# A change to a kernel

A Trainium2 kernel in Tile for eight cores. Each change is traced through the code before it is run; then its result is given, and at the end why.

## The inputs

From the reference program:

~~~python
D_MODEL = 1024
BATCH = 1
SEQ = 512
DEPTH = 2
N_MEM = 256
ROPE_THETA = 500000.0
EPS = 1e-6
BLOCK = 128
NEG = -1e30
MLA_HEADS = 8
MLA_NOPE = 64
MLA_ROPE = 32
MLA_V = 64
MLA_Q_LORA = 256
MLA_KV_LORA = 128
ML_HEADS = 4
ML_DK = 64
ML_DV = 64
ML_CONV = 4
ML_CHUNK = 128
SW_HEADS = 4
SW_HD = 64
SW_ROT = SW_HD // 4
SW_CONFIGS = ((128, 1), (512, 4), (2048, 16))
X_HEADS = 4
X_HD = D_MODEL // X_HEADS
D_FF = 256 * (-(-(8 * D_MODEL) // (3 * 256)))
MLA_W = MLA_HEADS * MLA_V
ML_W = ML_HEADS * ML_DV
SW_W = SW_HEADS * SW_HD
D_MIX = MLA_W + ML_W + SW_W
IN_SIZES = (MLA_Q_LORA, MLA_KV_LORA, MLA_ROPE,
            ML_HEADS * ML_DK, ML_HEADS * ML_DK, ML_W, ML_W, ML_HEADS, ML_HEADS,
            SW_W, SW_W, SW_W)
D_IN = sum(IN_SIZES)
kernel_name = "hybrid_mla_mlstm_dilated_swa_trunk"
_drawn_inputs = setup_float32
def setup_float32(seed: int = 0) -> dict:
    key = jax.random.key(0)
    ks = list(jax.random.split(key, 32))
    f32 = jnp.float32
    def w(shape, fan_in):
        return jax.random.normal(ks.pop(), shape, f32) * fan_in ** -0.5
    def gain(shape):
        return 1.0 + 0.02 * jax.random.normal(ks.pop(), shape, f32)
    def bias(shape, scale=0.01):
        return scale * jax.random.normal(ks.pop(), shape, f32)
    return {
        "x": jax.random.normal(ks.pop(), (BATCH, SEQ, D_MODEL), f32),
        "mem": jax.random.normal(ks.pop(), (BATCH, N_MEM, D_MODEL), f32),
        "w_in": w((DEPTH, D_MODEL, D_IN), D_MODEL),
        "mla_q_norm": gain((DEPTH, MLA_Q_LORA)),
        "mla_w_uq": w((DEPTH, MLA_Q_LORA, MLA_HEADS * (MLA_NOPE + MLA_ROPE)), MLA_Q_LORA),
        "mla_kv_norm": gain((DEPTH, MLA_KV_LORA)),
        "mla_w_ukv": w((DEPTH, MLA_KV_LORA, MLA_HEADS * (MLA_NOPE + MLA_V)), MLA_KV_LORA),
        "ml_conv_w": w((DEPTH, ML_CONV, 2 * ML_HEADS * ML_DK), ML_CONV),
        "ml_conv_b": bias((DEPTH, 2 * ML_HEADS * ML_DK)),
        "ml_b_i": bias((DEPTH, ML_HEADS), 0.1),
        "ml_b_f": jnp.linspace(3.0, 6.0, ML_HEADS, dtype=f32)[None, :] + bias((DEPTH, ML_HEADS)),
        "w_out": w((DEPTH, D_MIX, D_MODEL), D_MIX),
        "x_w_q": w((DEPTH, D_MODEL, D_MODEL), D_MODEL),
        "x_w_kv": w((DEPTH, D_MODEL, 2 * D_MODEL), D_MODEL),
        "x_w_o": w((DEPTH, D_MODEL, D_MODEL), D_MODEL),
        "w_gate_up": w((DEPTH, D_MODEL, 2 * D_FF), D_MODEL),
        "w_down": w((DEPTH, D_FF, D_MODEL), D_FF),
        "norm_mix_pre": gain((DEPTH, D_MODEL)),
        "norm_mix_post": gain((DEPTH, D_MODEL)),
        "norm_mem": gain((DEPTH, D_MODEL)),
        "norm_x_pre": gain((DEPTH, D_MODEL)),
        "norm_x_post": gain((DEPTH, D_MODEL)),
        "norm_ffn_pre": gain((DEPTH, D_MODEL)),
        "norm_ffn_post": gain((DEPTH, D_MODEL)),
    }
def setup_float32(seed=0):
    import zlib
    import numpy as np
    out = dict(_drawn_inputs(seed))
    spreads = {}
    factors = {'mla_q_norm': 4.307,
     'mla_kv_norm': 2.897,
     'ml_b_i': 3.158,
     'norm_x_pre': 3.219,
     'norm_x_post': 3.007,
     'norm_ffn_pre': 2.696,
     'norm_ffn_post': 3.547,
     'ml_conv_b': 4.594}
    for name, (base, spread) in spreads.items():
        noise = np.random.default_rng([zlib.crc32(name.encode()), seed]).standard_normal(out[name].shape)
        drawn = base * np.exp(spread * noise) if base else spread * noise
        out[name] = __import__('jax').numpy.asarray(drawn.astype(out[name].dtype))
    for name, factor in factors.items():
        out[name] = (out[name] * factor).astype(out[name].dtype)
    return out
def setup_inputs():
    return {k: jnp.asarray(v).astype(jnp.bfloat16) for k, v in setup_float32(0).items()}
~~~

## The kernel

This version passes the check below. Parts that the changes do not touch are left out, as marked.

~~~python
import numpy as np
import ml_dtypes
from concourse import mybir
import concourse.bass as bass
from concourse.libnrt import ArmIdentity
from concourse.kernels.custom_comms.operand import get_peer_info
BF = mybir.dt.bfloat16
F32 = mybir.dt.float32
HF = mybir.dt.float16
AF = mybir.ActivationFunctionType
OP = mybir.AluOpType
AX = mybir.AxisListType
G8 = [list(range(8))]
EPS = 1e-6
NEG = -1e30
DFF = 2816
HC = DFF // 8
def input_shard_spec():
    m = ("core_a", "core_b", "hbm")
    return {"x": (None, m, None), "w_down": (None, m, None)}
def _tables():
    f32 = np.float32
    tok = np.arange(512, dtype=f32)
    def rope(d):
        inv = (500000.0 ** (-np.arange(0, d, 2, dtype=f32) / d)).astype(f32)
        ang = tok[:, None] * inv[None, :]
        return np.cos(ang).astype(f32).T, np.sin(ang).astype(f32).T
# ... lines 28 to 31 left out
    for c in range(8):
# ... lines 33 to 39 left out
        C = np.concatenate([cs[:, t], cs[:, t]], 0)
        S = np.concatenate([-ss[:, t], ss[:, t]], 0)
        sq = np.ones((128, 64), f32)
        sq[0:16] = C
        sk = sq.copy()
        sq[64:80], sq[80:96], sq[96:112] = S, C, S
        sk[64:80], sk[80:96], sk[96:112] = C, S, S
# ... lines 47 to 75 left out
def kernel(tc, ins, outs):
# ... lines 77 to 82 left out
    V, A, P, Q, S = nc.vector, nc.scalar, nc.tensor, nc.gpsimd, nc.sync
    def coll(out_ap, in_ap, **kw):
        with tc.collective(replica_groups=G8, shared_outs=[out_ap], sems=1) as cc:
            (s,) = cc.sems
            inc = cc.remote_dma_broadcast_einops(out_ap, in_ap, remote_sem=s, **kw)
            cc.wait_inc(s, inc, acquire=[out_ap])
    from contextlib import ExitStack
    with ExitStack() as st:
        ET = mybir.EngineType
        st.enter_context(tc.manual_schedule(engines={ET.SP, ET.PE, ET.DVE, ET.Activation, ET.Pool}))
        cp = st.enter_context(tc.sbuf_pool(name="const", bufs=1))
        wp = st.enter_context(tc.sbuf_pool(name="w", bufs=1))
        ap = st.enter_context(tc.sbuf_pool(name="act", bufs=1))
        sp = st.enter_context(tc.sbuf_pool(name="small", bufs=1))
        pp = st.enter_context(tc.psum_pool(name="ps", bufs=6))
        def ps(name, dt=F32, shape=(128, 512)):
            return pp.tile(list(shape), dt, tag="b", name=name)
        def psl(name, dt=F32, shape=(128, 512)):
            return pp.tile(list(shape), dt, tag="L", bufs=2, name=name)
        pid_s = S.partition_id()
        par_s = pid_s % 2
        pid_v = V.partition_id()
        A_par_ml_q = (Q.partition_id() // 4) * (-1) + 1
        b_v = pid_v // 4
        junk = cp.tile([1, 64], HF, name="gatejunk")
        ngate = []
        def gate(ap_):
            i = len(ngate)
            ngate.append(i)
            S.dma_start(out=junk[0:1, 2 * i:2 * i + 2], in_=ap_)
        win_t = {}
        def load_win(l, part):
            if l not in win_t:
                win_t[l] = (wp.tile([128, 8, 2216], BF, tag="win", name=f"win{l}"),
                            wp.tile([128, 2, 8, 128], BF, tag="wuq", name=f"wuq{l}"),
                            wp.tile([128, 1024], BF, tag="wukv", name=f"wukv{l}"))
# ... lines 119 to 128 left out
        xn = ap.tile([64, 1024], BF, tag="th", name="xn")
        S.dma_start(out=xn[:], in_=ins["x"][0])
        com = cp.tile([128, 1216], BF, name="com")
        A.dma_start(out=com[:, 0:192], in_=cc_d[:, 0:192])
        ident = com[:, 0:128]
        sel64 = com[:, 128:192]
        mn_ext = com[:, 192:704].rearrange("p (j s) -> p j s", j=4)
        mt_ext = com[:, 704:1216].rearrange("p (j s) -> p j s", j=4)
        gnat = cp.tile([128, 128], BF, name="gnat")
        V.memset(gnat[:], 0.0)
        gnatA = cp.tile([32, 128], BF, name="gnatA")
        V.memset(gnatA[:], 0.0)
        A.dma_start(out=gnatA[0:16, :], in_=ins["norm_mix_pre"].rearrange("l (k p) -> (l k) p", p=128))
        A.dma_start(out=gnatA[16:20, :], in_=ins["mla_q_norm"].rearrange("l (k p) -> (l k) p", p=128))
        A.dma_start(out=gnatA[20:22, :], in_=ins["mla_kv_norm"][:, :])
        A.preload_act_table_set("natural_log_exp_and_others")
        vecs = ["norm_mix_pre", "norm_mix_post", "norm_mem", "norm_x_pre", "norm_x_post", "norm_ffn_pre", "norm_ffn_post"]
        def load_gnat():
            for i, n in enumerate(vecs):
                if i:
                    S.dma_start(out=gnat[16 * i:16 * i + 16, :], in_=ins[n].rearrange("l (k p) -> (l k) p", p=128))
        memx = wp.tile([128, 2, 2, 1024], BF, tag="wo", name="memx")
# ... lines 151 to 154 left out
        cf = cp.tile([128, 192], F32, name="cf")
        cbt = cp.tile([128, 1536], BF, name="cbt")
        S.dma_start(out=cf[:], in_=cf_d[bass.ds(pid_s, 1)].rearrange("o p c -> (o p) c"))
# ... lines 158 to 161 left out
        S.dma_start(out=cbt[:, 1024:1536], in_=cb_d[bass.ds(pid_s, 1), :, 1024:1536].rearrange("o p c -> (o p) c"))
        S.dma_start(out=com[:, 192:1216], in_=cc_d[:, 192:1216])
# ... lines 164 to 168 left out
        identh = cp.tile([128, 128], HF, name="identh")
        V.tensor_copy(identh[:], ident)
        ident125 = cp.tile([128, 128], BF, name="ident125")
        V.tensor_scalar(out=ident125[:], in0=ident, scalar1=1.25, scalar2=None, op0=OP.mult)
        gb, cvw, cvb, cws = [], [], [], []
        hv = Q.partition_id() % 4
        for l in range(2):
            g = cp.tile([8, 1], BF, name=f"gb{l}")
            Q.dma_start(out=g[0:4, :], in_=ins["ml_b_i"][l:l + 1, :].rearrange("o h -> h o"))
            Q.dma_start(out=g[4:8, :], in_=ins["ml_b_f"][l:l + 1, :].rearrange("o h -> h o"))
            cw = cp.tile([128, 4], BF, name=f"cw{l}")
            with nc.allow_non_contiguous_dma(reason="tiny"):
                for q in range(2):
                    Q.dma_start(out=cw[64 * q:64 * q + 64, :],
                                in_=ins["ml_conv_w"][l, :, bass.ds(hv * 64 + 256 * q, 64)].rearrange("t c -> c t"))
            cb0 = cp.tile([1, 128], BF, name=f"cb0{l}")
# ... lines 185 to 187 left out
            gf = cp.tile([8, 1], F32, name=f"gbf{l}")
            gb.append(gf)
            dg = cp.tile([128, 4, 128], BF, name=f"cdg{l}")
            cvw.append(dg)
            cws.append((g, cw))
        def small_prep(l):
            g, cw = cws[l]
            cwf = cp.tile([128, 4], F32, name=f"cwf{l}")
            V.tensor_copy(cwf[:], cw[:])
            for t in range(4):
                V.tensor_scalar(out=cvw[l][:, t, :], in0=ident, scalar1=cwf[:, t:t + 1], scalar2=None, op0=OP.mult)
        def gb_prep(l):
            V.tensor_copy(gb[l][:], cws[l][0][:])
        def load_kv(l):
            w = wp.tile([128, 8, 256], BF, tag=("xo", "xq")[l], name=f"wkv{l}")
            src = ins["x_w_kv"][l].rearrange("(k p) c -> p k c", p=128)
            for h in range(2):
                for k in range(0, 8, 4):
                    S.dma_start(out=w[:, k:k + 4, 128 * h:128 * h + 128], in_=src[:, k:k + 4, bass.ds(pid_s * 128 + 1024 * h, 128)])
            return w
        def load_wo(l):
            wo = wp.tile([128, 8, 1024], BF, tag="wo", name=f"wo{l}")
            src = ins["w_out"][l]
            for h in range(4):
                S.dma_start(out=wo[0:64, 2 * h:2 * h + 2, :], in_=src[128 * h:128 * h + 128, :].rearrange("(r p) c -> p r c", p=64))
            for h in range(4):
                o = par_s * (-256 if h < 2 else 256) + (768 if h < 2 else 512) + 128 * (h % 2)
                S.dma_start(out=wo[64:128, 2 * h:2 * h + 2, :], in_=src[bass.ds(o, 128), :].rearrange("(r p) c -> p r c", p=64))
            return wo
        def load_sq(l, n, tag):
            xq = wp.tile([128, 8, 1024], BF, tag=tag, name=f"{tag}{l}")
            src = ins[n][l].rearrange("(k p) c -> p k c", p=128)
            def part(a, b, n=1):
                for h in range(a, b, n):
                    S.dma_start(out=xq[:, h:h + n, :], in_=src[:, h:h + n, :])
            return xq, part
        def load_ffn(l):
            gu = wp.tile([128, 8, 2, HC], BF, tag="wo", name=f"gu{l}")
            src = ins["w_gate_up"][l].rearrange("(k p) c -> p k c", p=128)
            for h in range(2):
                for k in range(0, 8, 4):
                    S.dma_start(out=gu[:, k:k + 4, h, :], in_=src[:, k:k + 4, bass.ds(pid_s * HC + DFF * h, HC)])
            wd = wp.tile([128, 3, 1024], BF, tag="wd", name=f"wd{l}")
            def ld_wd():
                for k in range(2):
                    S.dma_start(out=wd[:, k, :], in_=ins["w_down"][l, 128 * k:128 * k + 128, :])
                S.dma_start(out=wd[0:96, 2, :], in_=ins["w_down"][l, 256:352, :])
            return gu, wd, ld_wd
        ones = cp.tile([128, 128], BF, name="ones")
        V.memset(ones[:], 1.0)
        o1024 = cp.tile([128, 128], BF, name="o1024")
        V.memset(o1024[:], 1.0 / 1024)
        o256 = cp.tile([128, 128], BF, name="o256")
        V.memset(o256[:], 1.0 / 256)
        o128 = cp.tile([128, 128], BF, name="o128")
        V.memset(o128[:], 1.0 / 128)
        onesf = cp.tile([128, 512], BF, name="onesf")
        Q.memset(onesf[:], 1.0)
        Vm = ap.tile([128, 4, 128], HF, name="Vm")
        Q.memset(Vm[:], 1.0)
        Vs = ap.tile([128, 4, 128], HF, name="Vs")
        Q.memset(Vs[:], 1.0)
        Vl = ap.tile([128, 4, 128], HF, name="Vl")
        Q.memset(Vl[:], 0.125)
        onef32 = cp.tile([1, 1], F32, name="onef32")
        V.memset(onef32[:], 1.0)
        zh = cp.tile([40, 2, 64], HF, name="zh")
        V.memset(zh[:], 0.0)
        MA = ap.tile([128, 8, 3, 64], HF, name="MA")
        Q.memset(MA[:], 0.0)
        MC = ap.tile([128, 8, 2, 64], HF, name="MC")
        Q.memset(MC[:], 0.0)
        MB = ap.tile([128, 8, 3, 64], HF, name="MB")
        Q.memset(MB[:], 0.0)
        xt = ap.tile([128, 8, 64], F32, name="xt0")
        xp = ps("xp", BF, (128, 8, 64))
        for k in range(8):
            P.transpose(xp[:, k, :], xn[:, k * 128:(k + 1) * 128], ident[0:64, 0:64])
        V.tensor_copy(xt[:], xp[:])
        gcol = cp.tile([128, 128], F32, name="gcol")
        gpa = ps("gpa", BF, (128, 32))
        P.transpose(gpa[:], gnatA[:], ident[0:32, 0:32])
        gcolA = cp.tile([128, 32], F32, name="gcolA")
        V.tensor_copy(gcolA[:], gpa[:])
        def gain_prep():
            gp = ps("gp", BF, (128, 128))
            P.transpose(gp[:], gnat[:], ident)
            V.tensor_copy(gcol[:], gp[:])
            V.tensor_copy(gcol[:, 0:16], gcolA[:, 0:16])
            for i, (a, b) in enumerate(((16, 48), (64, 80), (96, 8), (24, 56), (72, 88))):
                V.tensor_tensor(out=gpp[:, i, :], in0=gcol[:, a:a + 8], in1=gcol[:, b:b + 8], op=OP.mult)
        gpp = cp.tile([128, 5, 8], F32, name="gpp")
        def gain(i, l):
            return (gcol if i else gcolA)[:, 16 * i + 8 * l:16 * i + 8 * l + 8]
        def gbc(i, l, n=64):
            return gain(i, l).unsqueeze(2).to_broadcast([128, 8, n])
        def mem_prep():
            msq = cp.tile([128, 2], F32, name="msq")
            mjunk = ap.tile([128, 2, 8, 64], BF, tag="E", name="mjunk")
            for t in range(2):
                A.activation(out=mjunk[:].rearrange("p a b c -> p (a b c)"), in_=memn[:, t, :], func=AF.Square, accum_out=msq[:, t:t + 1])
            mrs = cp.tile([128, 2], F32, name="mrs")
# ... lines 290 to 294 left out
            mT = [wp.tile([128, 8, 256], HF, tag=("wd", "mT1")[l], name=f"mT{l}") for l in range(2)]
            for k2 in range(4):
                mp = ps("mp", HF, (128, 2, 256))
                for kk in range(2):
                    for t in range(2):
                        k = 2 * k2 + kk
                        P.transpose(mp[:, kk, t * 128:(t + 1) * 128], mm[:, t, k * 128:(k + 1) * 128], identh[:])
                A.copy(out=mT[1][:, 2 * k2:2 * k2 + 2, :], in_=mp[:])
            gcolm = [cp.tile([128, 8], F32, name=f"gcolm{l}") for l in range(2)]
            def ev(l):
                V.tensor_copy(gcolm[l][:], gain(2, l))
                for k in range(0, 8, 2):
                    Q.tensor_tensor(out=mT[l][:, k:k + 2, :], in0=mT[1][:, k:k + 2, :],
                                    in1=gcolm[l][:, k:k + 2].unsqueeze(2).to_broadcast([128, 2, 256]), op=OP.mult)
            return mT, ev
        def mem_kv(l, mT):
            kvs = ap.tile([128, 512], HF, tag=("kvs", "mlk")[l], bufs=(2, 1)[l], name=f"kvs{l}")
            def k_mm():
                kp = ps("kp")
                for k in range(8):
                    P.matmul(kp[:, 0:256], lhsT=WKV[l][:, k, 0:128], rhs=mT[:, k, :], start=(k == 0), stop=(k == 7))
                return lambda: A.copy(out=kvs[:, 0:256], in_=kp[:, 0:256])
            def v_mm():
                vp = ps("vp")
                for t in range(2):
                    for k in range(8):
                        P.matmul(vp[:, t * 128:(t + 1) * 128], lhsT=mT[:, k, t * 128:(t + 1) * 128], rhs=WKV[l][:, k, 128:256],
                                 start=(k == 0), stop=(k == 7))
                return lambda: A.copy(out=kvs[:, 256:512], in_=vp[:, 0:256])
            return kvs, k_mm, v_mm
        def kv_send(l, kvs):
            KV = ap.tile([128, 8, 512], HF, tag="KV", name=f"KV{l}")
            coll(KV[:], kvs[:], repeat="R p f -> S p R f")
            return KV
        def bc(t, n):
            return t.unsqueeze(1).to_broadcast([t.shape[0], n, t.shape[1]])
        eps_t = cp.tile([128, 1], F32, name="eps")
        V.memset(eps_t[:], EPS)
        def rsqrt(o, i, b=None):
            A.activation(out=o, in_=i, func=AF.Ln, bias=eps_t[:, 0:1])
            A.activation(out=o, in_=o, func=AF.Exp, scale=-0.5, bias=0.0 if b is None else b[:, 0:1])
        c60 = cp.tile([128, 1], F32, name="c60")
        V.memset(c60[:], 60.0)
        def sigm(o, i, n=128):
            A.activation(out=o, in_=i, func=AF.Relu, bias=c60[0:n, 0:1])
            A.activation(out=o, in_=o, func=AF.Exp, scale=-1.0, bias=c60[0:n, 0:1])
            A.activation(out=o, in_=o, func=AF.Ln, bias=1.0)
            A.activation(out=o, in_=o, func=AF.Exp, scale=-1.0)
        def inv(o, i):
            A.activation(out=o, in_=i, func=AF.Ln)
            A.activation(out=o, in_=o, func=AF.Exp, scale=-1.0)
        def warm(n):
            wt = ps("warm")
            for i in range(n):
                P.matmul(wt[:], lhsT=ones[:], rhs=onesf[:], start=True, stop=True)
        def post_pre(fa, fb, x, gp, gn, gi, first_x=False, gap=None):
            if gn is not None:
                xgo = sp.tile([128, 8, 64], HF, tag="xgo", name="xgo")
                V.tensor_tensor(out=xgo[:], in0=x[:], in1=gbc(*gn), op=OP.mult)
            sq = sp.tile([128, 8, 64], BF, tag="sq", name="sq")
            yg = ap.tile([128, 8, 64], HF, tag="brep", name="yg")
            yg2 = ap.tile([128, 8, 64], HF, tag="arep", name="yg2")
# ... lines 357 to 364 left out
            for k in range(8):
                P.matmul(mp[:, 0:64], lhsT=o1024[:], rhs=sq[:, k, :], start=(k == 0), stop=(k == 7))
            after = gap() if gap else None
            rsf = sp.tile([128, 64], F32, tag="rsf", name="rsf")
            rs = sp.tile([128, 64], HF, tag="rsh", name="rsh")
            A.activation(out=rsf[:], in_=mp[:, 0:64], func=AF.Ln, bias=eps_t[:, 0:1])
            A.activation(out=rs[:], in_=rsf[:], func=AF.Exp, scale=-0.5)
            xn_ = sp.tile([128, 8, 64], F32, tag="x", bufs=2, name="x")
            xg = sp.tile([128, 8, 64], HF, tag="xg", name="xg")
            def do_x():
                V.tensor_tensor(out=yg[:], in0=yg[:], in1=bc(rs[:], 8), op=OP.mult)
                V.tensor_tensor(out=xn_[:], in0=yg[:], in1=x[:], op=OP.add)
            def do_g():
                V.tensor_tensor(out=yg2[:], in0=yg2[:], in1=bc(rs[:], 8), op=OP.mult)
                V.tensor_tensor(out=xg[:], in0=yg2[:], in1=xgo[:], op=OP.add)
            if gn is None:
                xb = ap.tile([128, 8, 64], BF, tag="Y", name="xb")
                V.tensor_tensor(out=yg[:], in0=yg[:], in1=bc(rs[:], 8), op=OP.mult)
                V.tensor_tensor(out=xb[:], in0=yg[:], in1=x[:], op=OP.add)
                return xb
            if first_x:
                do_x()
                do_g()
            else:
                do_g()
                do_x()
            sq2 = sp.tile([128, 8, 64], BF, tag="sq", name="sq2")
# ... lines 392 to 395 left out
        nl16 = cp.tile([128, 1], F32, name="nl16")
        V.memset(nl16[:], -float(np.log(16.0)))
        def pre_rs(sq, b=None):
            mp = ps("ms2")
            for k in range(8):
                P.matmul(mp[:, 0:64], lhsT=o1024[:], rhs=sq[:, k, :], start=(k == 0), stop=(k == 7))
            rs = sp.tile([128, 64], F32, tag="rs_pre", name="rs_pre")
            rsqrt(rs[:], mp[:, 0:64], b)
            return rs
        def first_pre(x, gi, l):
            xg = sp.tile([128, 8, 64], HF, tag="xg", name="xg")
            V.tensor_tensor(out=xg[:], in0=x[:], in1=gbc(gi, l), op=OP.mult)
            sq2 = sp.tile([128, 8, 64], BF, tag="sq", name="sq2")
            A.activation(out=sq2[:], in_=x[:], func=AF.Square)
            return xg, sq2
        def prep(Wl, l):
            w = Wl[0]
            ex = wp.tile([128, 2, 8, 4, 48], BF, tag="wex", name=f"wex{l}")
# ... lines 414 to 426 left out
        def prep_k(Wl, l):
            w = Wl[0]
            wkr = wp.tile([128, 8, 128], BF, tag="wkr", name=f"wkr{l}")
            V.memset(wkr[:, :, 0:64], 0.0)
            V.tensor_copy(wkr[:, :, 64:96], w[:, :, 384:416])
            V.tensor_copy(wkr[:, :, 96:112], w[:, :, 400:416])
            V.tensor_copy(wkr[:, :, 112:128], w[:, :, 384:400])
            return wkr
        def prep_u(Wl):
            u = Wl[1]
            V.tensor_copy(u[:, :, :, 96:112], u[:, :, :, 80:96])
            V.tensor_copy(u[:, :, :, 112:128], u[:, :, :, 64:80])
        def mixer_in(xg, sq, Wl, Wp, l):
            GA = ap.tile([40, 2, 8, 64], HF, tag="DR", name=f"GA{l}")
            RAB = ap.tile([128, 8, 8, 64], HF, tag="H", name=f"RAB{l}")
            RA, RB = RAB[:, 0:5], RAB[:, 5:8]
            with tc.collective(replica_groups=G8, shared_outs=[GA[:], RAB[:]], sems=4) as cc:
                def send(i, o, n, **kw):
                    inc = cc.remote_dma_broadcast_einops(o, n, remote_sem=cc.sems[i], **kw)
                    cc.wait_inc(cc.sems[i], inc, acquire=[o])
                return mixer_in_(xg, sq, Wl, Wp, l, GA, RA, RB, send)
        def mixer_in_(xg, sq, Wl, Wp, l, GA, RA, RB, send):
# ... lines 449 to 460 left out
            def sw_mm(qk):
                g = ps("swg")
                for h in range(4):
                    for k in range(8):
                        P.matmul(g[0:64, h * 64:h * 64 + 64], lhsT=w[:, k, 1448 + 256 * qk + 64 * h:1512 + 256 * qk + 64 * h],
                                 rhs=xg[:, k, :], start=(k == 0), stop=(k == 7))
                        P.matmul(g[64:112, h * 64:h * 64 + 64], lhsT=ex[:, qk, k, h, :], rhs=xg[:, k, :], start=(k == 0), stop=(k == 7))
                return g
            def sw_ev(qk, g):
                V.tensor_tensor(out=MA[0:112, 0:4, qk, :], in0=g[0:112, 0:256].rearrange("p (h t) -> p h t", h=4),
                                in1=bc(rt[0:112, qk, :], 4), op=OP.mult)
                A.copy(out=MA[0:112, 4:8, qk, :], in_=MA[0:112, 0:4, qk, :])
            def ml_mm(a):
                g = ps("mlg")
                for h in range(4):
                    for k in range(8):
                        for q in range(2):
                            P.matmul(g[64 * q:64 * q + 64, h * 64:h * 64 + 64], lhsT=w[:, k, a + 256 * q + 64 * h:a + 256 * q + 64 * h + 64],
                                     rhs=xg[:, k, :], start=(k == 0), stop=(k == 7))
                return g
            v = sp.tile([128, 3, 64], F32, tag="cv", name="cv")
            V.tensor_tensor(out=v[:], in0=cq[:, 0:192].rearrange("p (t c) -> p t c", t=3), in1=bc(rs[:], 3), op=OP.mult)
            vs = sp.tile([128, 3, 64], BF, tag="cvs", name="cvs")
            A.activation(out=vs[:], in_=v[:], func=AF.Square)
            zb = sp.tile([8, 2, 64], F32, tag="zb", name="zb")
            V.tensor_tensor(out=zb[:, 0, :], in0=zg[0:8, 0:64], in1=rs[0:8, :], op=OP.mult)
            V.tensor_scalar(out=zb[:, 0, :], in0=zb[:, 0, :], scalar1=gb[l][:, 0:1], scalar2=None, op0=OP.add)
            t1 = sp.tile([8, 64], F32, tag="t1", name="t1")
# ... lines 489 to 505 left out
            crs = sp.tile([128, 2, 64], F32, tag="crs", name="crs")
            rsqrt(crs[:], cm[:, 0:128].rearrange("p (t c) -> p t c", t=2))
            rt = sp.tile([128, 2, 64], F32, tag="rt", name="rt")
            V.tensor_tensor(out=rt[:, 0, :], in0=tsq, in1=rs[:], op=OP.mult)
            V.tensor_tensor(out=rt[:, 1, :], in0=tsk, in1=rs[:], op=OP.mult)
            kr = sp.tile([128, 64], F32, tag="kr", name="kr")
            V.tensor_tensor(out=kr[64:128, :], in0=cq[64:128, 192:256], in1=tq[64:128, :], op=OP.mult)
            krb = sp.tile([128, 64], HF, tag="krb", name="krb")
            V.tensor_tensor(out=krb[64:128, :], in0=kr[64:128, :], in1=rs[64:128, :], op=OP.mult)
            vg = sp.tile([128, 3, 64], HF, tag="cvg", name="cvg")
# ... lines 516 to 522 left out
            for h in range(8):
                for k in range(2):
                    P.matmul(qp[:, h * 64:h * 64 + 64], lhsT=wuq[:, k, h, :], rhs=vg[:, k, :], start=(k == 0), stop=(k == 1))
            kp = ps("kp2")
            for h in range(8):
# ... lines 528 to 531 left out
            V.tensor_tensor(out=MB[:, :, 0, :], in0=qp[:].rearrange("p (h t) -> p h t", h=8), in1=bc(tq, 8), op=OP.mult)
            A.copy(out=MB[0:64, :, 1, :], in_=k3[0:64])
            V.tensor_copy(MB[64:128, :, 2, :], k3[64:128])
            A.copy(out=MB[64:128, :, 1, :], in_=kx[64:128, 0:64].unsqueeze(1).to_broadcast([64, 8, 64]))
            send(1, RB, MB[:], rearrange="R p S g f -> S p g R f")
            g2 = ml_mm(416)
            sw_ev(1, g1)
            brep = ap.tile([128, 512], F32, tag="brep", name="brep")
            arep = ap.tile([128, 512], F32, tag="arep", name="arep")
            mrep = ap.tile([128, 512], F32, tag="mrep", name="mrep")
            acol = sp.tile([128, 4], F32, tag="acol", name="acol")
            def gates():
                gi_ = ps("gi")
                P.matmul(gi_[:], lhsT=sel_i, rhs=GA[:, 0], start=True, stop=True)
                gf_ = ps("gf")
                P.matmul(gf_[:], lhsT=sel_f, rhs=GA[:, 1], start=True, stop=True)
                V.tensor_tensor_scan(out=brep[:], data0=onesf[:], data1=gf_[:], initial=0.0, op0=OP.mult, op1=OP.add)
                V.tensor_tensor(out=arep[:], in0=gi_[:], in1=brep[:], op=OP.subtract)
            if l == 0:
                g3 = ml_mm(928)
            V.tensor_tensor(out=MA[:, 0:4, 2, :], in0=g2[:, 0:256].rearrange("p (h t) -> p h t", h=4), in1=bc(rs[:], 4), op=OP.mult)
            A.copy(out=MA[:, 4:8, 2, :], in_=MA[:, 0:4, 2, :])
            send(2, RA[:, 0:3], MA[:], rearrange="R p S g f -> S p g R f")
            if l == 1:
# ... lines 556 to 558 left out
            for h in range(4):
                for k in range(8):
                    P.matmul(g4[0:64, h * 64:h * 64 + 64], lhsT=w[:, k, 1960 + 64 * h:2024 + 64 * h], rhs=xg[:, k, :], start=(k == 0), stop=(k == 7))
            V.tensor_tensor(out=MC[:, 0:4, 0, :], in0=g3[:, 0:256].rearrange("p (h t) -> p h t", h=4), in1=bc(rs[:], 4), op=OP.mult)
            A.copy(out=MC[:, 4:8, 0, :], in_=MC[:, 0:4, 0, :])
            V.tensor_tensor(out=MC[0:64, :, 1, :].rearrange("p (b h) t -> p b h t", b=2),
                            in0=g4[0:64, 0:256].rearrange("p (h t) -> p h t", h=4).unsqueeze(1).to_broadcast([64, 2, 4, 64]),
# ... lines 566 to 570 left out
        def mixer(got_g, RA, RB, l, early=None, extra=None):
            brep, arep, mrep, acol = got_g
            def own(t, par):
                return t.rearrange("p (T b u) -> p T b u", T=4, b=2)[:, :, bass.ds(par, 1), :].rearrange("p T o u -> p T (o u)")
            par_ml = b_v * (-1) + 1
            mown = ap.tile([128, 4, 64], F32, tag="mown", name="mown")
            emn = ap.tile([64, 4, 64], F32, tag="emn", name="emn")
            E = ap.tile([128, 6, 128], F32, tag="E", name="E")
            def gates_a():
                V.tensor_tensor_scan(out=mrep[:], data0=arep[:], data1=arep[:], initial=NEG, op0=OP.max, op1=OP.max)
            def gates_ac():
                ac = ps("ac", F32, (128, 4))
                for j in range(4):
                    P.matmul(ac[:, j:j + 1], lhsT=arep[0:1, j * 128:(j + 1) * 128], rhs=onef32[0:1, 0:1], start=True, stop=True)
                V.tensor_copy(acol[:], ac[:])
            def gates_e():
                V.tensor_tensor(out=emn[:], in0=own(brep[0:64, :], par_ml), in1=mown[0:64], op=OP.add)
                A.activation(out=emn[:], in_=emn[:], func=AF.Exp, scale=-1.0)
            def gates_f():
                V.tensor_scalar(out=emn[:], in0=emn[:], scalar1=1e30, scalar2=None, op0=OP.min)
            def gates_b():
                V.tensor_copy(mown[:], own(mrep[:], par_ml))
                mo2 = mown[:].rearrange("p (q T) u -> p q (T u)", q=2)
                mm2 = mml.rearrange("p (j t) -> p j t", j=2)
                for j in range(2):
                    A.activation(out=E[:, j, :], in_=mo2[:, 1, :], func=AF.Exp, scale=-1.0, bias=acol[:, j:j + 1])
                for bi in range(4):
                    p, j = ((1, 2), (1, 3), (0, 0), (0, 1))[bi]
                    V.scalar_tensor_tensor(out=E[:, 2 + bi, :], in0=mo2[:, p, :], scalar=acol[:, j:j + 1], in1=mm2[:, j % 2, :], op0=OP.subtract, op1=OP.max)
                A.activation(out=E[:, 2:6], in_=E[:, 2:6], func=AF.Exp, scale=-1.0)
            ra = RA.rearrange("p g r t -> p g (r t)")
            rb = RB.rearrange("p g r t -> p g (r t)")
            Y = ap.tile([128, 8, 64], HF, tag="Y", name="Y")
            def own_y(par):
                return Y[64:128].rearrange("p (T b) u -> p T b u", b=2)[:, :, bass.ds(par, 1), :].rearrange("p T o u -> p T (o u)")
            def stA(q_ap, k_ap, nk, maskN):
                n = nk * 128
                s1 = ps("s1")
                P.matmul(s1[:, 0:n], lhsT=ident, rhs=maskN, start=True, stop=False)
                P.matmul(s1[:, 0:n], lhsT=q_ap, rhs=k_ap[:, 0:n], start=False, stop=True)
                nm = sp.tile([128, 1], F32, tag="nm", bufs=6, name="nm")
                V.tensor_reduce(out=nm[:], in_=s1[:, 0:n], axis=AX.X, op=OP.max, negate=True)
                dg = sp.tile([128, 128], BF, tag="dg", bufs=6, name="dg")
                V.tensor_scalar(out=dg[:], in0=ident, scalar1=nm[:, 0:1], scalar2=None, op0=OP.mult)
                return dg
            def stB(dg, q_ap, k_ap, nk, maskT, idm, scale):
                n = nk * 128
                s2 = ps("s2")
                P.matmul(s2[:, 0:n], lhsT=idm, rhs=maskT, start=True, stop=False)
                for j in range(nk):
                    P.matmul(s2[:, j * 128:(j + 1) * 128], lhsT=k_ap[:, j * 128:(j + 1) * 128], rhs=q_ap, start=False, stop=False)
                P.matmul(s2[:, 0:n].rearrange("p (j t) -> p j t", j=nk), lhsT=ones[:],
                         rhs=dg[:].unsqueeze(1).to_broadcast([128, nk, 128]), start=False, stop=True)
                pt = sp.tile([128, 4, 128], HF, tag="pt", bufs=4, name="pt")
                A.activation(out=pt[:, 0:nk, :], in_=s2[:, 0:n].rearrange("p (j t) -> p j t", j=nk), func=AF.Exp, scale=scale)
                return pt
            def stC(pt, nk, Vv):
                o = ps("o", F32, (128, 128))
                for j in range(nk):
                    P.matmul(o[:], lhsT=Vv[:, j, :], rhs=pt[:, j, :], start=(j == 0), stop=(j == nk - 1))
                return o
            swq = ap.tile([112, 256], HF, tag="swq", name="swq")
# ... lines 633 to 638 left out
            mdg = [stA(*mla[i], mn_ext[:, 3 - i:4, :]) for i in range(4)]
            A.copy(out=Vm[:, :, 0:64], in_=vtm[:])
            def sB(p):
                return stB(sdg[p], *swa[p], mskH[:, 2 - 2 * p:4, :], ident125[:], 0.125)
            def finish_sw(pts):
                o = ps("o", F32, (128, 2, 128))
                for p in range(2):
                    for j in range(2 * p + 2):
                        P.matmul(o[:, p, :], lhsT=Vs[:, j, :], rhs=pts[p][:, j, :], start=(j == 0), stop=(j == 2 * p + 1))
                r = sp.tile([128, 2, 128], F32, tag="r2", bufs=2, name="r2")
                inv(r[64:128], o[0:64])
                return o, r
            def end_sw(o, r):
                V.tensor_tensor(out=own_y(b_v), in0=o[64:128].rearrange("p q (T u) -> p (q T) u", u=64),
                                in1=r[64:128].rearrange("p q (T u) -> p (q T) u", u=64), op=OP.mult)
            def mla_o(pts):
                o = ps("o", F32, (128, 4, 128))
                for i in range(4):
                    for j in range(i + 1):
                        P.matmul(o[:, i, :], lhsT=Vm[:, j, :], rhs=pts[i][:, j, :], start=(j == 0), stop=(j == i))
                return o
            def mla_r(o):
                r = sp.tile([64, 4, 128], F32, tag="r", name="r")
                inv(r[:], o[64:128])
                return r
            def mla_y(o, r):
                V.tensor_tensor(out=Y[0:64].rearrange("p (q a) b -> p q (a b)", q=4), in0=o[0:64], in1=r[:], op=OP.mult)
            em2 = emn[:].rearrange("p (q T) u -> p q (T u)", q=2)
            def ml_s(p):
                nk = 2 * p + 2
                s2 = ps("sl")
                for j in range(nk):
                    P.matmul(s2[:, j * 128:(j + 1) * 128], lhsT=mlk[:, j * 128:(j + 1) * 128], rhs=mlq[:, p * 128:(p + 1) * 128], start=True, stop=True)
                pt = sp.tile([128, 4, 128], HF, tag="pt", bufs=4, name="pt")
                V.tensor_tensor(out=pt[:, 0:nk, :], in0=s2[:, 0:nk * 128].rearrange("p (j t) -> p j t", j=nk),
                                in1=E[:, 4 - 4 * p:4 - 4 * p + nk, :], op=OP.mult)
                return pt
            def ml_o(pts, rest):
# ... lines 677 to 680 left out
                r = sp.tile([128, 2, 128], F32, tag="r2", bufs=2, name="r2")
                V.scalar_tensor_tensor(out=r[0:64], in0=o[0:64], scalar=-1.0, in1=em2, op0=OP.mult, op1=OP.max)
                V.tensor_tensor(out=r[64:128], in0=r[0:64], in1=o[0:64], op=OP.max)
                mo = sp.tile([128, 2, 128], F32, tag="mo", name="mo")
# ... lines 685 to 689 left out
            def mB(i):
                return stB(mdg[i], *mla[i], mt_ext[:, 3 - i:4, :], ident, 96.0 ** -0.5)
            p0 = mB(0)
            p1 = mB(1)
# ... lines 694 to 698 left out
            og = ap.tile([128, 4, 64], F32, tag="og", name="og")
# ... lines 700 to 704 left out
            th = ap.tile([128, 512], F32, tag="th", name="th")
# ... lines 706 to 722 left out
            mlq = ap.tile([64, 256], HF, tag="mlq", name="mlq")
            V.tensor_tensor(out=mlq[:].rearrange("p (T u) -> p T u", T=4), in0=own(cv[0:64, :], par_ml),
                            in1=own(th[0:64, :], par_ml), op=OP.mult)
            mlk = ap.tile([64, 512], HF, tag="mlk", name="mlk")
# ... lines 727 to 739 left out
            YR = ap.tile([128, 8, 64], HF, tag="YR", name=f"YR{l}")
            coll(YR[:], Y[:], rearrange="R p S f -> S p R f")
            return YR, Y
        def proj4(W, src, m0):
            yp = ps("prj", F32, (128, 256))
            for m in range(4):
                for k in range(8):
                    P.matmul(yp[:, m * 64:m * 64 + 64], lhsT=W[:, k, (m0 + m) * 128:(m0 + m + 1) * 128], rhs=src[:, k, :], start=(k == 0), stop=(k == 7))
            return yp
        def cross(x, xg, sq, KV, Wq, Wo, l, gap):
            qa = proj4(Wq, xg, 0)
            rs = pre_rs(sq, nl16)
            qb = proj4(Wq, xg, 4)
            qs = sp.tile([128, 8, 64], HF, tag="qs", name="qs")
            sc = ps("sc")
            for i, q in enumerate((qa, qb)):
                V.tensor_tensor(out=qs[:, 4 * i:4 * i + 4, :], in0=q[:].rearrange("p (k t) -> p k t", k=4), in1=bc(rs[:], 4), op=OP.mult)
                for h in (2 * i, 2 * i + 1):
                    pr = slice(64 * (h // 2), 64 * (h // 2) + 64)
                    cr = slice(256 * (h % 2), 256 * (h % 2) + 256)
                    for kk in range(2):
                        P.matmul(sc[pr, cr], lhsT=qs[:, 2 * h + kk, :], rhs=KV[:, 2 * h + kk, 0:256], start=(kk == 0), stop=(kk == 1))
            mx = sp.tile([128, 2], F32, tag="mx", name="mx")
            s3 = sc[:].rearrange("p (h m) -> p h m", h=2)
            V.tensor_reduce(out=mx[:], in_=s3, axis=AX.X, op=OP.max, negate=True)
            pe = sp.tile([128, 2, 256], HF, tag="pe", name="pe")
            for h in range(2):
                A.activation(out=pe[:, h, :], in_=s3[:, h, :], func=AF.Exp, bias=mx[:, h:h + 1])
            warm(3)
            tp = ps("tp", HF, (128, 2, 2, 128))
            for h in range(2):
                for t in range(2):
                    P.transpose(tp[:, h, t, :], pe[:, h, t * 128:(t + 1) * 128], identh[:])
            pT = sp.tile([128, 2, 2, 128], HF, tag="pT", name="pT")
            V.tensor_copy(pT[:, 0], tp[:, 0])
            A.copy(out=pT[:, 1], in_=tp[:, 1])
            sm = ps("sm", F32, (128, 2, 2, 64))
            for h in range(2):
                for t in range(2):
                    P.matmul(sm[:, h], lhsT=ones[:], rhs=pT[:, h, t].rearrange("p (g q) -> p g q", g=2), start=(t == 0), stop=(t == 1))
            ri = sp.tile([128, 2, 2, 64], F32, tag="ri", name="ri")
            inv(ri[:], sm[:])
            os_ = sp.tile([128, 8, 64], HF, tag="os", name="os")
            for g in range(2):
                op_ = ps("op", F32, (128, 256))
                for h in (2 * g, 2 * g + 1):
                    for d in range(2):
                        q = 2 * (h % 2) + d
                        for t in range(2):
                            P.matmul(op_[:, q * 64:q * 64 + 64], lhsT=KV[:, 2 * h + d, 256 + t * 128:384 + t * 128],
                                     rhs=pT[:, h % 2, t, g * 64:g * 64 + 64], start=(t == 0), stop=(t == 1))
                V.tensor_tensor(out=os_[:, 4 * g:4 * g + 4].rearrange("p (h d) t -> p h d t", d=2), in0=op_[:].rearrange("p (h d t) -> p h d t", h=2, d=2),
                                in1=ri[:, :, g].unsqueeze(2).to_broadcast([128, 2, 2, 64]), op=OP.mult)
            return post_pre(lambda: proj4(Wo, os_, 0), lambda: proj4(Wo, os_, 4), x, (4, l), (5, l), 1 + 3 * l, first_x=True, gap=gap)
        def ffn(x, xg, sq, gu, wd, l, mid=None, late=None):
            rs = pre_rs(sq)
            warm(4 if l == 0 else 8)
            hn = sp.tile([128, 8, 64], HF, tag="qs", name="hn")
            H = ap.tile([128, 8, 8, 64], HF, tag="H", name=f"H{l}")
            with tc.collective(replica_groups=G8, shared_outs=[H[:]], sems=2) as cc:
                for c in range(2):
                    V.tensor_tensor(out=hn[:, 4 * c:4 * c + 4, :], in0=xg[:, 4 * c:4 * c + 4, :], in1=bc(rs[:], 4), op=OP.mult)
                    inc = cc.remote_dma_broadcast_einops(H[:, 4 * c:4 * c + 4], hn[:, 4 * c:4 * c + 4, :], remote_sem=cc.sems[c], repeat="R p k f -> S p k R f")
                    cc.wait_inc(cc.sems[c], inc, acquire=[H[:, 4 * c:4 * c + 4]])
# ... lines 804 to 813 left out
            hid = ap.tile([128, 3, 512], HF, tag="hid", name="hid")
            gs, th, gv = [], [], []
            for i, (o, n) in enumerate(sizes):
                gs.append(ap.tile([128, 512], F32, tag=("brep", "arep", "E")[i], name="gs"))
                th.append(ap.tile([128, 512], HF, tag=("th", "mrep", "og")[i], name="fth"))
                gv.append(ap.tile([128, 512], HF, tag="kvs", bufs=2, name="gv"))
            def fa(i):
                n = sizes[i][1]
                V.tensor_scalar(out=gs[i][0:n], in0=acc[i][0][0:n, :], scalar1=-60.0, scalar2=None, op0=OP.max)
                e1 = ap.tile([128, 512], F32, tag="DR", name="fe")
                A.activation(out=e1[0:n], in_=gs[i][0:n], func=AF.Exp, scale=-1.0)
                A.activation(out=e1[0:n], in_=e1[0:n], func=AF.Ln, bias=1.0)
                A.activation(out=th[i][0:n], in_=e1[0:n], func=AF.Exp, scale=-1.0)
                V.tensor_tensor(out=gv[i][0:n], in0=gs[i][0:n], in1=acc[i][1][0:n, :], op=OP.mult)
            def fb(i):
                n = sizes[i][1]
                V.tensor_tensor(out=hid[0:n, i, :], in0=gv[i][0:n], in1=th[i][0:n], op=OP.mult)
            def dmm(d, m, i):
                n = sizes[i][1]
                P.matmul(d[:], lhsT=wd[0:n, i, m * 128:(m + 1) * 128], rhs=hid[0:n, i, :], start=(i == 0), stop=(i == 2))
# ... lines 834 to 844 left out
            DRa = ap.tile([128, 4, 8, 2, 64], HF, tag="DR", name=f"DR{l}")
            ya, yb = psl("fya", F32, (128, 256)), psl("fyb", F32, (128, 256))
            def send(c, cc):
                D = ap.tile([128, 2, 8, 64], HF, tag=("brep", "arep", "th", "mrep")[c], name="D")
                V.tensor_copy(D[:, 0], dps[2 * c][:].rearrange("p (s t) -> p s t", s=8))
                A.copy(out=D[:, 1], in_=dps[2 * c + 1][:].rearrange("p (s t) -> p s t", s=8))
                inc = cc.remote_dma_broadcast_einops(DRa[:, c], D[:], remote_sem=cc.sems[c], rearrange="R p m S f -> S p R m f")
                cc.wait_inc(cc.sems[c], inc, acquire=[DRa[:, c]])
            def fy(c):
                yp = (ya, yb)[c // 2]
                for q in range(8):
                    P.matmul(yp[:, (c % 2) * 128:(c % 2) * 128 + 128], lhsT=ident, rhs=DRa[:, c, q].rearrange("p m t -> p (m t)"), start=(q == 0), stop=(q == 7))
            with tc.collective(replica_groups=G8, shared_outs=[DRa[:]], sems=4) as cc:
                for m in range(4):
                    dmm(dps[m], m, 2)
# ... lines 860 to 867 left out
            if late is not None:
                late()
            args = (x, (6, 1), None, 0) if l == 1 else (x, (6, 0), (0, 1), 2)
            return post_pre(lambda: (fy(0), fy(1), ya)[2], lambda: (fy(2), fy(3), yb)[2], *args)
        x = xt
        xg, sq = first_pre(x, 0, 0)
        mT, mt_ev = mem_prep()
        Wk = prep_k(W0, 0)
# ... lines 876 to 880 left out
        KV = None
        WKV = [None, None]
        kvs0 = None
        for l in range(2):
            if l == 1:
                gate(xg[0:1, 7, 0:2])
                load_win(1, 5)
            got = mixer_in(xg, sq, Wl, (Wl[1], Wk, Wx), l)
            if l == 1:
                KV = kv_send(1, kvs1)
            gate(got[1][0:1, 3, 0, 0:2])
            def extra():
                nonlocal kvs0
                kvs0, k_mm, v_mm = mem_kv(0, mT[0])
                k_mm()()
                v_mm()()
            if l == 0:
                WKV[0] = load_kv(0)
            wo = load_wo(l)
            xq, xq_part = load_sq(l, "x_w_q", "xq")
            xq_part(0, 4)
            YR, Yl = mixer(*got, l, *((lambda: mt_ev(0), extra) if l == 0 else (None, None)))
            if l == 0:
                KV = kv_send(0, kvs0)
            else:
                warm(7)
            gate(Yl[64:65, 7, 62:64])
            xq_part(4, 8, 2)
            xo, xo_part = load_sq(l, "x_w_o", "xo")
            xo_part(0, 8)
            if l == 0:
                WKV[1] = load_kv(1)
            gu, wd, ld_wd = load_ffn(l)
            if l == 1:
                ld_wd()
            x, xg, sq = post_pre(lambda: proj4(wo, YR, 0), lambda: proj4(wo, YR, 4), x, (1, l), (3, l), 3 * l, gap=lambda: (warm(4), mt_ev(1) if l == 0 else None)[0])
            if l == 0:
                kvs1, k_mm1, v_mm1 = mem_kv(1, mT[1])
            x, xg, sq = cross(x, xg, sq, KV, xq, xo, l, k_mm1 if l == 0 else lambda: warm(5))
            def mid(hn):
                nonlocal Wl, Wx
                gate(hn[0:1, 7, 0:2])
                load_win(1, 1)
                ld_wd()
                load_win(1, 0)
                load_win(1, 3)
                Wl = load_win(1, 4)
                v_mm1()()
                small_prep(1)
                gb_prep(1)
                Wx = prep(Wl, 1)
            def late():
                nonlocal Wk
                Wk = prep_k(Wl, 1)
                prep_u(Wl)
            if l == 0:
                x, xg, sq = ffn(x, xg, sq, gu, wd, l, mid, late)
            else:
                xb = ffn(x, xg, sq, gu, wd, l)
        fp = ps("fp", BF, (128, 512))
        for k in range(8):
            P.transpose(fp[64 * (k // 4):64 * (k // 4) + 64, (k % 4) * 128:(k % 4) * 128 + 128], xb[:, k, :], ident)
        fin = ap.tile([128, 512], BF, tag="YR", name="fin")
        V.tensor_copy(fin[:], fp[:])
        fall = ap.tile([128, 8, 512], BF, tag="H", name="fall")
        where = {}
        for k in range(128):
            a = ArmIdentity(k, n=128)
            where[a.logical] = a.pa
        def route(logical):
            return get_peer_info(where[logical], where[logical - logical % 8])
        with tc.collective(replica_groups=G8, shared_outs=[fall[:]], sems=2) as cc:
            for arm in tc.SwitchCoreId([ET.Pool], n=128):
                r = arm.logical % 8
                if r:
                    to = route(arm.logical)
                    cc.remote_dma(fall[:, r], fin[:], remote_sem=cc.sems[r // 4], pid=to.peer_pid,
                                  routing_id=to.peer_routing_id, dma_engine_mask=to.peer_dma_mask)
                else:
                    cc.wait_entry_barrier(synchronizes=[fall[:]])
                    for s, (a, b) in enumerate(((1, 4), (4, 8))):
                        inc = sum(route(arm.logical + q).peer_dma_mask.bit_count() for q in range(a, b))
                        cc.wait_inc(cc.sems[s], inc, acquire=[fall[:, a:b]])
        dst = out[0].rearrange("(r t) (h f) -> t r h f", r=8, h=2)
        with tc.If(pid_s == 0):
            for h in range(2):
                S.dma_start(out=dst[:, 0, h, :], in_=fin[64 * h:64 * h + 64])
            for a, b in ((1, 4), (4, 8)):
                for h in range(2):
                    S.dma_start(out=dst[:, a:b, h, :], in_=fall[64 * h:64 * h + 64, a:b])
~~~

## The check

Each version is built for the chip and then run in the instruction-level simulator with its race detector on. The run must end, and the outputs must be finite and agree with the reference within bounds. A version can fail by a data race, a semaphore race, a deadlock, NaN or inf, wrong values, a read of memory that it has not written, or a refusal by the build. The simulator fills memory that was never written with NaN and refuses most reads of bytes that still belong to an earlier tile. Tile gives a tile its slot at its first write; tiles of one tag take their slots in the order in which the code first writes them, while other ready work may be reordered; a deadlock over slots is found when the kernel is built. The race detector takes semaphore waits and drains, with what follows from them, as order. Queue order serves between TensorE's matmuls and transposes, except in the row-tile case below; on another engine it does not order a compute instruction's write after an earlier compute instruction's read, whatever the distance. It also counts as data races, when nothing orders them, two engines on one PSUM bank and 32-partition quadrant, reads included; two matmuls from different row tiles of one tiling mode into one bank and quadrant; and two Pool instructions in which different Q7 cores both read or both write the same 16 partitions, the cores being counted from each operand's start partition. A wait on an engine's compute instruction covers its earlier compute instructions. Most reads of SBUF or PSUM bytes last written under another tensor's name are refused, padding included.

## Change 1, to the kernel above

~~~diff
--- before.py
+++ after.py
@@ -102,6 +102,7 @@
         pid_s = S.partition_id()
         par_s = pid_s % 2
         pid_v = V.partition_id()
+        pid_a = A.partition_id()
         A_par_ml_q = (Q.partition_id() // 4) * (-1) + 1
         b_v = pid_v // 4
         junk = cp.tile([1, 64], HF, name="gatejunk")
@@ -747,7 +748,10 @@
                     P.matmul(yp[:, m * 64:m * 64 + 64], lhsT=W[:, k, (m0 + m) * 128:(m0 + m + 1) * 128], rhs=src[:, k, :], start=(k == 0), stop=(k == 7))
             return yp
         def cross(x, xg, sq, KV, Wq, Wo, l, gap):
-            qa = proj4(Wq, xg, 0)
+            qa = ps("qa", F32, (128, 256))
+            for k in range(8):
+                for m in range(4):
+                    P.matmul(qa[:, m * 64:m * 64 + 64], lhsT=Wq[:, k, m * 128:m * 128 + 128], rhs=xg[:, k, :], start=(k == 0), stop=(k == 7))
             rs = pre_rs(sq, nl16)
             qb = proj4(Wq, xg, 4)
             qs = sp.tile([128, 8, 64], HF, tag="qs", name="qs")
@@ -898,14 +902,18 @@
                 WKV[0] = load_kv(0)
             wo = load_wo(l)
             xq, xq_part = load_sq(l, "x_w_q", "xq")
-            xq_part(0, 4)
+            xq_part(0, 4 if l == 0 else 3)
             YR, Yl = mixer(*got, l, *((lambda: mt_ev(0), extra) if l == 0 else (None, None)))
             if l == 0:
                 KV = kv_send(0, kvs0)
             else:
                 warm(7)
             gate(Yl[64:65, 7, 62:64])
-            xq_part(4, 8, 2)
+            if l == 0:
+                xq_part(4, 8, 2)
+            else:
+                xq_part(3, 5, 2)
+                xq_part(5, 8, 3)
             xo, xo_part = load_sq(l, "x_w_o", "xo")
             xo_part(0, 8)
             if l == 0:
@@ -937,12 +945,13 @@
                 x, xg, sq = ffn(x, xg, sq, gu, wd, l, mid, late)
             else:
                 xb = ffn(x, xg, sq, gu, wd, l)
-        fp = ps("fp", BF, (128, 512))
+        fp = ps("fp", BF, (64, 1024))
+        fin = ap.tile([64, 1024], BF, tag="YR", name="fin")
         for k in range(8):
-            P.transpose(fp[64 * (k // 4):64 * (k // 4) + 64, (k % 4) * 128:(k % 4) * 128 + 128], xb[:, k, :], ident)
-        fin = ap.tile([128, 512], BF, tag="YR", name="fin")
-        V.tensor_copy(fin[:], fp[:])
-        fall = ap.tile([128, 8, 512], BF, tag="H", name="fall")
+            P.transpose(fp[:, k * 128:(k + 1) * 128], xb[:, k, :], ident)
+        V.tensor_copy(fin[:, 0:512], fp[:, 0:512])
+        A.copy(out=fin[:, 512:1024], in_=fp[:, 512:1024])
+        fall = ap.tile([64, 8, 1024], BF, tag="H", name="fall")
         where = {}
         for k in range(128):
             a = ArmIdentity(k, n=128)
@@ -961,10 +970,9 @@
                     for s, (a, b) in enumerate(((1, 4), (4, 8))):
                         inc = sum(route(arm.logical + q).peer_dma_mask.bit_count() for q in range(a, b))
                         cc.wait_inc(cc.sems[s], inc, acquire=[fall[:, a:b]])
-        dst = out[0].rearrange("(r t) (h f) -> t r h f", r=8, h=2)
+        dst = out[0].rearrange("(r t) c -> t r c", r=8)
         with tc.If(pid_s == 0):
-            for h in range(2):
-                S.dma_start(out=dst[:, 0, h, :], in_=fin[64 * h:64 * h + 64])
-            for a, b in ((1, 4), (4, 8)):
-                for h in range(2):
-                    S.dma_start(out=dst[:, a:b, h, :], in_=fall[64 * h:64 * h + 64, a:b])
+            S.dma_start(out=dst[:, 0, :], in_=fin[:])
+            S.dma_start(out=dst[:, 1:4, :], in_=fall[:, 1:4])
+        with tc.If(pid_a == 0):
+            A.dma_start(out=dst[:, 4:8, :], in_=fall[:, 4:8])
~~~

### Trace

1. The hunks in order.
 - `pid_a = A.partition_id()`: a core-id register on ScalarE.
 - `cross`: `qa` becomes one PSUM tile [128,256] F32 of tag "b", with `k` as the outer loop and `m` inside.
 - Weights: for `l == 1`, `xq` loads as `xq_part(0, 3)`, `(3, 5, 2)`, `(5, 8, 3)`.
 - Tail: `fp` is [64,1024] BF, `fin` [64,1024] BF on tag "YR", `fall` [64,8,1024] BF on tag "H". `fin` is written by VectorE and ScalarE.
 - Output: `dst` is `t r c`. SP stores rows 0 and 1:4, and ScalarE stores 4:8 under `tc.If(pid_a == 0)`.

2. Do the new weight pieces cover `xq`? `range(0,3,1)` gives slices 0, 1, 2. `range(3,5,2)` gives 3:5, and `range(5,8,3)` gives 5:8. Every k from 0 to 7 is written once in the same tile, and Tile derives the semaphores for the matmuls. `l == 0` keeps 0 to 3, then 4:6 and 6:8. Coverage is complete.

3. `qa`, run by hand. The tile is 256 × 4 = 1024 bytes in one 2 KiB bank, and each matmul writes all 128 partitions, so all four quadrants.
 - k=0, m=0 has `start=True`: columns 0-63 are written and their bits set.
 - k=0, m=1 has `start=True`: the Trainium skill's PSUM page says the first matmul of a group clears the written-bits of the whole bank on every quadrant it writes. Bits of 0-63 go clear, and 64-127 are set.
 - m=2 and m=3 repeat this. After k=0 only columns 192-255 have bits set.
 - k=1, m=0 has `start=False`: bits are clear, so it overwrites and the k=0 product is lost. The same holds for m=1 and m=2, while m=3 adds.
 - k=4 and k=7 add normally, since all bits are set by then.

 Columns 0-191 of `qa` therefore lack the k=0 term, one eighth of the contraction.

4. Does another line save those sums? `proj4` runs `for m` outside `for k`, so each group closes before the next start. `ml_mm` does interleave two groups, but at `g[64 * q:64 * q + 64, ...]`, hence in different quadrants. Nothing zeroes `qa` or drops the start flags. `qs` for heads 0 and 1 is read straight from `qa`, feeding scores and softmax in both layers. On a chip the values would be finite and wrong, provided that the kernel builds.

5. Are the tail's transposes legal? `xb[:, k, :]` is [128,64] BF, giving [64,128] at `fp[:, k*128:(k+1)*128]`. `fp` takes 1024 × 2 = 2048 bytes, exactly one bank. Counts are even and no group accumulates, so bit clearing is harmless. VectorE and ScalarE then read the two halves of one bank on the same quadrants. Would they collide? Both belong to the tensor `fp`, and Tile orders two engines' accesses to one bank within a tensor. That closes the bank question.

6. Do the stores read written bytes? `fin[:, 0:512]` and `fin[:, 512:1024]` cover the tile before `cc.remote_dma(fall[:, r], fin[:], ...)`. `cc.wait_inc(cc.sems[s], inc, acquire=[fall[:, a:b]])` covers 1:4 and 4:8, the ranges that SP and ScalarE store. `fall[:, 0]` is never read. Shapes agree: [64,3,1024] and [64,4,1024].

7. Space. "YR" grows from 1024 to 2048 bytes per partition. "H" held 8 × 8 × 64 × 2 = 8192, and `fall` now needs 8 × 1024 × 2 = 16384. Having only 64 partitions saves nothing, since the bytes are reserved on all 128. Growth is 9216 bytes, so the total is worth forming.

8. Printed tiles before the change, in bytes per partition, small ones padded to 32.
 - `cp`: `junk` to `ident125` 7424; two layers of `g`, `cw`, `cb0`, `gf`, `dg`, `cwf` 2816; the rest 3360. Sum 13600.
 - `wp`: win 35456, wuq 4096, wukv 2048, wo, xo and xq 16384 each, wd 6144, mT1 4096, wex 6144, wkr 2048. Sum 109184.
 - `ap`: th 2048, Vm/Vs/Vl 3072, MA/MC/MB 8192, xt0 2048, E 3072, kvs 2048, mlk 1024, KV 8192, brep/arep/mrep 6144, Y 1024, DR 8192, H 8192, mown and emn 2048, swq 512, og 1024, mlq 512, YR 1024, hid 3072. Sum 61440.
 - `sp`: norm tiles with "x" doubled 7808, mixer inputs 3712, attention tiles (`pt` 4096, `r2` 2048, `r` 2048, `dg` 1536, `mo` 1024, `nm`, `acol`) 10976, cross tiles 5152. Sum 27648.

 Total 211872. Left-out lines may add tiles but cannot lower this.

9. The limit. The Trainium skill's SBUF page gives 224 KiB per partition less 16 KiB of DMA-descriptor scratch, about 208 KiB, or 212992 bytes. `Q.dma_start` uses that scratch. Before the change 1120 bytes were spare at most, which suits a passing version that reuses tags closely. Afterwards the printed sum is 211872 + 9216 = 221088, which is 8096 over. Could a pool close early? All four are entered on one `ExitStack` and live to the end, and a tag's slot takes its largest tile. The overrun stands.

10. Ranking. Two faults stand. The overrun of about 8 KiB from `fall` on tag "H" is met while the kernel is built. The lost k=0 products in `qa` would appear on a chip, on every schedule, if the build found room. The only doubt about the first is the exact size of the scratch. The forecast is a refusal by the build for lack of SBUF space, with wrong values as the alternative.

Verdict before the run: the build refuses it (chance of passing: 2 in 100).

### Result

The version was refused by the build.

~~~text
ValueError: Not enough space for pool "small" with 27 kb per partition, max_allocated=0 in MemoryType.SB. There was 18.9375 kb per partition left
Pool allocated at kernel.py:107
~~~

## Trying a fix

Steps 7 to 9: "small" needs 27 kb against 18.9375 left, 8256 bytes short. `fall` added 8192 and `fin` 1024, so both must move: `fall` onto idle "win", `fin` onto "E". Step 3's interleaved starts in `qa` get one start for the bank.

~~~diff
--- before.py
+++ after.py
@@ -752,5 +752,5 @@
             for k in range(8):
                 for m in range(4):
-                    P.matmul(qa[:, m * 64:m * 64 + 64], lhsT=Wq[:, k, m * 128:m * 128 + 128], rhs=xg[:, k, :], start=(k == 0), stop=(k == 7))
+                    P.matmul(qa[:, m * 64:m * 64 + 64], lhsT=Wq[:, k, m * 128:m * 128 + 128], rhs=xg[:, k, :], start=(k == 0 and m == 0), stop=(k == 7 and m == 3))
             rs = pre_rs(sq, nl16)
             qb = proj4(Wq, xg, 4)
@@ -947,10 +947,10 @@
                 xb = ffn(x, xg, sq, gu, wd, l)
         fp = ps("fp", BF, (64, 1024))
-        fin = ap.tile([64, 1024], BF, tag="YR", name="fin")
+        fin = ap.tile([64, 1024], BF, tag="E", name="fin")
         for k in range(8):
             P.transpose(fp[:, k * 128:(k + 1) * 128], xb[:, k, :], ident)
         V.tensor_copy(fin[:, 0:512], fp[:, 0:512])
         A.copy(out=fin[:, 512:1024], in_=fp[:, 512:1024])
-        fall = ap.tile([64, 8, 1024], BF, tag="H", name="fall")
+        fall = wp.tile([64, 8, 1024], BF, tag="win", name="fall")
         where = {}
         for k in range(128):
~~~

"win" holds 35456 bytes and "E" 3072, so 16384 and 2048 fit without growth; the pools return to their old total, 960 bytes under the limit. Both tags' earlier tiles are finished by the tail. In `qa`, the first matmul clears the bank's bits, so the other first products overwrite and later ones add. The remaining risks are the single start and stop over four column ranges, and the untested ScalarE store under its own `tc.If`. Chance of passing: 82 in 100.

The patched version was refused by the build.

~~~text
ValueError: tc.If if_I-3170: instruction I-5793 in arm block tile_context_88_test_kernel_if_I-3170_false executes on engine SP, but the condition value is only available on Activation — engines without the condition value skip the If's arms entirely, so this work would never execute and anything synchronizing with it would deadlock at the join. Make the condition value available on SP (e.g. values_load(..., engines=...) or alloc_registers(..., engines=...) that include it), or move this work out of the If.
~~~

### A second try, on top of the first

The first try's cause was right: the space refusal is gone and a fault that it hid shows; the run does not yet judge the `qa` patch. The message says that SP instruction I-5793 lies in the false arm of an If whose value only Activation holds. `tc.If(pid_a == 0)` is the only printed If on such a value, from `A.partition_id()`. No printed line gives it an Else or an SP instruction, so the instruction is likely one that the build adds there, perhaps a wait for the collective or for SP's stores. The change's split into a second, ScalarE-only If set this off. Every engine with work in an If needs its value. Moving the last store into `tc.If(pid_s == 0)` gives the passing version's form; no printed line gives one value on both engines. `pid_a` then has no use.

~~~diff
--- before.py
+++ after.py
@@ -103,5 +103,4 @@
         par_s = pid_s % 2
         pid_v = V.partition_id()
-        pid_a = A.partition_id()
         A_par_ml_q = (Q.partition_id() // 4) * (-1) + 1
         b_v = pid_v // 4
@@ -975,4 +974,3 @@
             S.dma_start(out=dst[:, 0, :], in_=fin[:])
             S.dma_start(out=dst[:, 1:4, :], in_=fall[:, 1:4])
-        with tc.If(pid_a == 0):
-            A.dma_start(out=dst[:, 4:8, :], in_=fall[:, 4:8])
+            S.dma_start(out=dst[:, 4:8, :], in_=fall[:, 4:8])
~~~

One SP-only If now holds all three stores, as the passing version held its six on SP, so no arm depends on a value that SP lacks. The stores cover rows 0, 1:4 and 4:8 and read only `fin` and the acquired parts of `fall`. No tile is added. Still untested are, among others, the simulator's view of the single start and stop in `qa`, and the reuse of "win" as a shared destination. Chance of passing: 83 in 100.

The patched version passed the check.

The run confirms the patched version in the simulator; it was not run on a chip. No run tested the `qa` hunk alone, so it is not proven singly. The patch cures each refusal for the check. It gives up part of the change: ScalarE's store of rows 4:8 goes to SP. The other place to mend is `pid_a = A.partition_id()`, whose value SP would also have to hold. That the build adds the SP instruction is a guess.

## Why change 1 failed

Tiles of one tag share slots sized to the largest, and this decides the first refusal. Before the change `fall` matched the 8192 bytes of `RAB` and `H`, and `fin` the 1024 of `YR`, so neither tag grew. Taking only the growth of "H" back would still leave the build 64 bytes short.

The second refusal rests on the rule that the build's own message states: an engine without an If's condition value skips its arms, so no work in them may fall to that engine. Before the change one If on `pid_s` held only SP's stores.

For `qa` the PSUM page's rule holds: a start clears the bits of the whole bank on the quadrants that its matmul writes, so no start may come in that bank and those quadrants while another column range still has products to add. With `k` outside, as here, the patch lets one start serve all four ranges. `proj4` was protected by closing each group before the next began. The effect of the repeated starts was not run.

On a chip. The build refuses this version, so no program exists and nothing reaches a chip.

The trace in hindsight. Steps 7 to 9 decided the first refusal: growth of 9216 bytes, then the tile-by-tile sum. Step 9's 8096 is the excess of the printed tiles alone over 212992 bytes; the message's shortage is 8256. The 160 bytes between them are unexplained by printed lines: left-out tiles, which step 8 allowed for, or the exact limit. The refusal shows that the total does not fit, which was step 10's doubt; it does not give the scratch's exact size.

Step 10 counted two faults and there was a third, so its alternative of wrong values, should the build find room, was incomplete: the first try found room and was refused again. Its naming of `fall` alone for the overrun was also incomplete, since `fin` adds 1024 bytes. Step 1 lists the If on `pid_a`, and step 6 checks the bytes that its store reads, but no step asks which engines hold the condition's value. Steps 3 and 4 on `qa` rest on the PSUM page and printed lines; no run tested the fault they describe, since the build refused change 1, and the first try had already changed the flags.

To carry over. When a change gives a tile a longer row, whatever its partition count, compare its per-partition bytes with the largest tile of its tag, and in a nearly full SBUF add up all pools in bytes. When it adds an If, ask also whether every engine with work in its arms holds the condition's value.
